# A change to a kernel

A Trainium2 kernel in raw Bass for eight cores. Each change is traced through the code before it is run; then its result is given, and at the end why.

## The inputs

From the reference program:

~~~python
D_MODEL = 1024
BATCH = 8
SEQ = 2048
DEPTH = 2
MEM_LEN = 256
POOL_GROUPS = 4
POOL_GROUP_DIM = D_MODEL // 16
POOL_WIDTH = POOL_GROUPS * POOL_GROUP_DIM
POOL_WINDOWS = (2, 4, 8, 16)
FOX_HEADS = 8
FOX_HEAD_DIM = 64
FOX_WIDTH = FOX_HEADS * FOX_HEAD_DIM
Q_BLOCK = 128
SGU_GROUPS = 4
SGU_GROUP_DIM = D_MODEL // 16
SGU_WIDTH = SGU_GROUPS * SGU_GROUP_DIM
SGU_CHUNK = 128
N_BRANCH = 3
OFF_A = 0
OFF_Q = OFF_A + POOL_WIDTH
OFF_K = OFF_Q + FOX_WIDTH
OFF_V = OFF_K + FOX_WIDTH
OFF_F = OFF_V + FOX_WIDTH
OFF_C = OFF_F + FOX_HEADS
OFF_G = OFF_C + 2 * SGU_WIDTH
N_IN = OFF_G + N_BRANCH * D_MODEL
XATTN_HEADS = 4
XATTN_HEAD_DIM = D_MODEL // XATTN_HEADS
D_FF = 4 * D_MODEL
EPS = 1e-6
NEG = -1e30
kernel_name = "hybrid_pool_fox_sgu_gated_block"
def setup_inputs(seed: int = 0) -> dict:
    key = jax.random.key(seed)
    ks = jax.random.split(key, 24)
    L, D = DEPTH, D_MODEL
    nrm = lambda k, shape, fan_in: jax.random.normal(k, shape, jnp.float32) * (fan_in ** -0.5)
    gain = lambda k, shape: 1.0 + 0.05 * jax.random.normal(k, shape, jnp.float32)
    b_forget = jnp.linspace(1.0, 6.0, FOX_HEADS, dtype=jnp.float32)[None, :] + 0.1 * jax.random.normal(ks[3], (L, FOX_HEADS), jnp.float32)
    return {
        "x": jax.random.normal(ks[0], (BATCH, SEQ, D), jnp.float32),
        "mem": jax.random.normal(ks[1], (BATCH, MEM_LEN, D), jnp.float32),
        "norm_mix_g": gain(ks[2], (L, D)),
        "w_in": nrm(ks[4], (L, D, N_IN), D),
        "b_forget": b_forget,
        "pool_w": nrm(ks[5], (L, POOL_GROUPS, POOL_GROUP_DIM, POOL_GROUP_DIM), POOL_GROUP_DIM),
        "pool_scale": gain(ks[6], (L, POOL_WIDTH)),
        "sgu_norm_g": gain(ks[7], (L, SGU_WIDTH)),
        "sgu_w": nrm(ks[8], (L, SGU_GROUPS, SGU_CHUNK, SGU_CHUNK), SGU_CHUNK),
        "sgu_b": gain(ks[9], (L, SGU_GROUPS, SGU_CHUNK)),
        "w_branch_a": nrm(ks[10], (L, POOL_WIDTH, D), POOL_WIDTH),
        "w_branch_b": nrm(ks[11], (L, FOX_WIDTH, D), FOX_WIDTH),
        "w_branch_c": nrm(ks[12], (L, SGU_WIDTH, D), SGU_WIDTH),
        "b_gate": 0.01 * jax.random.normal(ks[13], (L, N_BRANCH * D), jnp.float32),
        "w_out": nrm(ks[14], (L, D, D), D),
        "norm_xattn_g": gain(ks[15], (L, D)),
        "norm_mem_g": gain(ks[16], (L, D)),
        "w_xq": nrm(ks[17], (L, D, D), D),
        "w_xkv": nrm(ks[18], (L, D, 2 * D), D),
        "w_xo": nrm(ks[19], (L, D, D), D),
        "norm_ffn_g": gain(ks[20], (L, D)),
        "w_ff1": nrm(ks[21], (L, D, D_FF), D),
        "w_ff2": nrm(ks[22], (L, D_FF, D), D_FF),
        "final_norm_g": gain(ks[23], (D,)),
    }
~~~

## The kernel

This version passes the check below. Parts that the changes do not touch are left out, as marked.

~~~python
import numpy as np
from contextlib import ExitStack
import concourse.bass as bass
import concourse.mybir as mybir
from concourse.bass_utils import run_bass_kernel_spmd
F32 = mybir.dt.float32
BF16 = mybir.dt.bfloat16
AF = mybir.ActivationFunctionType
ALU = mybir.AluOpType
D = 1024
S = 2048
DEPTH = 2
MEM = 256
TT = 512
NTT = S // TT
OFF_A, OFF_Q, OFF_K, OFF_V, OFF_F, OFF_C, OFF_G = 0, 256, 768, 1280, 1792, 1800, 2312
N_IN = 5384
EPS = 1e-6
VPL = 61
NV = VPL * DEPTH + 8
C_ID, C_U, C_INV, C_NEG, NCST = 0, 128, 256, 288, 416
NWS = 7
PAGE = 256
NHC = 4
COLUMNS = {"proj": 2048, "f": 2048, "p1": 2048, "gv": 2048, "gu": 2048, "kv": 2048, "p2": 512, "mix": 600, "turn": 560, "nmm": 512, "wo": 4096,
           "mg": 1024, "mh": 1024, "xs": 8192, "xd": 2048, "xo": 4096, "ff1": 4096}
class Sig:
    def __init__(self, name):
        self.name, self.sem, self.n, self.at = name, None, 0, {}
    def up(self, event, by=1):
        self.n += by
        self.at[event] = self.n
        return by
class Eng:
    def __init__(self, h, dry):
        self.h, self.dry, self.past = h, dry, {}
    def wait_ge(self, sig, event):
        if self.dry:
            return
        v = sig.at[event]
        if self.past.get(sig.name, 0) < v:
            self.past[sig.name] = v
            self.h.wait_ge(sig.sem, v)
class Dry:
    def nothing(self, *a, **k):
        return self
# ... lines 47 to 49 left out
    def __init__(self, items, free=None):
        self.items, self.turn, self.got = list(items), 0, {}
        self.free = {} if free is None else free
    def take(self, user, sig, event):
        i = self.items[self.turn % len(self.items)]
        self.turn += 1
        self.got[user] = (i, self.free.get(i))
        self.free[i] = (sig, event)
class Sigs:
    def __init__(self):
        self.every = []
        def s(name):
            self.every.append(Sig(name))
            return self.every[-1]
# ... lines 64 to 71 left out
        self.prob, self.acopy, self.pacopy = s("prob"), s("acopy"), s("pacopy")
        self.half, self.tanh, self.gvcopy, self.vrs = s("half"), s("tanh"), s("gvcopy"), s("vrs")
        self.kvcopy, self.sig, self.gcopy, self.hcopy = s("kvcopy"), s("sig"), s("gcopy"), s("hcopy")
        self.xprob, self.xln, self.xrden, self.relu = s("xprob"), s("xln"), s("xrden"), s("relu")
# ... lines 76 to 81 left out
        self.cube, self.inner, self.gelu, self.gsq = s("cube"), s("inner"), s("gelu"), s("gsq")
        self.wcm, self.vscaled, self.mixb, self.mixed = s("wcm"), s("vscaled"), s("mixb"), s("mixed")
        self.gated, self.added, self.merged = s("gated"), s("added"), s("merged")
        self.x, self.xpn, self.hid = s("x"), s("xpn"), s("hid")
# ... lines 86 to 90 left out
        self.vecs, self.cst, self.wf, self.wbd, self.wsg, self.sgb = s("vecs"), s("cst"), s("wf"), s("wbd"), s("wsg"), s("sgb")
        self.rows = [[s("rows%d_%d" % (hc, t)) for t in range(NTT)] for hc in range(NHC)]
        self.mem = s("mem")
        self.xsave = [s("xsave%d" % t) for t in range(NTT)]
        self.out = s("out")
def build(n_layers=DEPTH):
    nc = bass.Bass("TRN2", target_bir_lowering=False)
    def din(name, shape):
        return nc.dram_tensor(name, list(shape), F32, kind="ExternalInput").ap()
# ... lines 100 to 118 left out
    outT = nc.dram_tensor("outT", [8, 128, S], F32, kind="ExternalOutput").ap()
    xs_t = nc.dram_tensor("xsave", [8, 128, S], F32).ap()
    total = nc.sbuf_top - nc.sbuf_base - 128
    outer = ExitStack()
    outer.enter_context(nc.sbuf_tensor("slab", [128, total], mybir.dt.uint8))
    base0 = nc.sbuf_base - total
    ps = outer.enter_context(nc.psum_tensor("ps", [128, 8, 512], F32))
    names = {}
    top = [(base0 + PAGE - 1) // PAGE * PAGE]
    def at(name, shape, dt, place):
        names[name] = names.get(name, -1) + 1
        return nc.alloc_sbuf_tensor_at("%s%d" % (name, names[name]), list(shape), dt, offset=place)
    def size(shape, dt):
        n = int(np.prod(shape[1:])) * (4 if dt == F32 else 2)
        return (n + PAGE - 1) // PAGE * PAGE
    def new(name, shape, dt):
        place = top[0]
        top[0] += size(shape, dt)
        assert top[0] <= base0 + total, (name, top[0] - base0 - total)
        return at(name, shape, dt, place)
    class Area:
        def __init__(self, start, n):
            self.at, self.end = start, start + n
        def put(self, name, shape, dt):
            place = self.at
            self.at += size(shape, dt)
            assert self.at <= self.end, (name, self.at - self.end)
            return at(name, shape, dt, place)
    XR = top[0]
    top[0] += 65536
    A = new("A", [128, 8, S], BF16)
    MR = top[0]
    top[0] += 32768
    CR = top[0]
    top[0] += 32768
    WS = top[0]
# ... lines 155 to 158 left out
    TB = top[0]
# ... lines 160 to 183 left out
    MT = xa.at
# ... lines 185 to 206 left out
    wsg = at("wsg", [128, 4, 128], F32, mr.at - 2048)
    wcm = mr.put("wcm", [128, 4, 128], BF16)
    bT = mr.put("bT", [128, 2, 128], F32)
    mg = at("mg", [128, 8, S], BF16, MR)
# ... lines 211 to 220 left out
    G = at("G", [128, 8, D], BF16, CR)
    H = at("H", [128, 8, D], BF16, CR + 16384)
# ... lines 223 to 225 left out
    def col(i):
        return vecs[:, i:i + 1]
    def cols(t):
        return slice(t * TT, (t + 1) * TT)
    def at3(a, c):
        return a.rearrange("p (a c) -> p a c", c=c)
# ... lines 232 to 235 left out
        def __init__(self, items, oldest=False):
            self.last = 0
            self.items, self.turn, self.oldest = [i if isinstance(i, tuple) else (i,) for i in items], 0, oldest
# ... lines 239 to 261 left out
    def begin_loads():
        while wanted and slots:
            name = wanted.pop(0)
            w_at[name] = slots.pop(0)
            plan.append(("load", name))
            if name[0] == "qkv" and name[3] == 1 and name[1:3] == (0, 0):
                plan.append(("wf", 0))
            if name[0] == "qkv" and name[3] == 2:
                for which in range(3):
                    plan.append(("load2", name[:3] + (which,)))
    def want(name, pieces, done, after=()):
        w_src[name] = (pieces, after)
        ending[done[0]] = (name, done[1], done[2])
        wanted.append(name)
    def step(*what):
        if what[0] == "free":
            held.discard(what[1])
            return
        plan.append(what)
        if what in ending:
            name, sig, event = ending[what]
            slots.append((w_at[name][0], (sig, event)))
            begin_loads()
    def steps(*whats):
        for what in whats:
            step(*what)
    def cols256(src, q):
        return [(slice(0, 8), slice(0, 256), src[:, q * 256:q * 256 + 256])]
    def norm(n, src, gcol, dst, ready, ring, tw=TT, pair=(), dst_free=()):
        norm_of[n] = (src, gcol, dst, ready, tw, pair, dst_free, 4 if pair else 8)
        ring_of[n] = ring
        Rsr.take(n, s.normed, (n, 7))
    def nsq(n, lo=0, hi=8):
        pair = norm_of[n][5]
        for i in range(lo, hi):
            if pair:
                Tr.take(("nsq", n, i), s.gsum if pair[i // 2] == "pool" else s.dsum, (n, i // 2))
                step("nsq", n, i)
            else:
                Sqr.take((n, i), s.pnorm, (n, i))
                step("nsq", n, i)
    def nadd(n, lo, hi):
        for j in range(lo, hi):
            Sqr.take((n, j), s.pnorm, (n, j))
            step("nadd", n, j)
    def nmm(n, lo=0, hi=None):
        if lo == 0 and n in ring_of:
            take(ring_of[n], ("norm", n), s.rstd, n)
            held.add(bank["norm", n][0])
        for j in range(lo, norm_of[n][7] if hi is None else hi):
            step("nmm", n, j)
    def nend(n):
        step("nrs", n)
        held.discard(bank["norm", n][0])
        ended[bank["norm", n][0]] = len(plan)
        for dc in range(8):
            step("nout", n, dc)
    def sides(n):
        if norm_of[n][5]:
            units = [(3.4, lambda: nsq(n, 0, 2))] + [(3.4, lambda i=i: (nadd(n, i - 1, i), nsq(n, 2 * i, 2 * i + 2))) for i in (1, 2, 3)]
            units += [(3.4, lambda: nadd(n, 3, 4)), (4, lambda: nmm(n, 0, 4))]
        else:
            units = [(1.6, lambda: nsq(n, 0, 2)), (1.6, lambda: nsq(n, 2, 4))]
            units += [(1.6, lambda i=i: (nmm(n, i, i + 1), nsq(n, i + 4, i + 5) if i < 4 else None)) for i in range(8)]
        def mean():
            step("nrs", n)
            held.discard(bank["norm", n][0])
            ended[bank["norm", n][0]] = len(plan)
        return units + [(0, mean)] + [(2 if dc else 6, lambda dc=dc: step("nout", n, dc)) for dc in range(8)]
# ... lines 331 to 344 left out
    def weight(groups):
        return sum(f[0] for f in groups)
    PAIR = ("pool", "dve", "pool", "dve")
    def work(a):
        n = 0
        for st in plan[a:]:
            if st[0] == "score":
                n += 2 * (512 - max(0, st[4] - 4 * st[3]) * 128)
            elif st[0] == "value":
                n += 2 * 72 * (4 - max(0, st[4] - 4 * st[3]))
            elif st[0] == "ff2":
                n += 8 * st[6]
            else:
                n += COLUMNS.get(st[0], 0)
        return n / 1000
    def mix_norm(l, t, ring):
        n = ("mix", l, t)
        if l == 0:
            ready, free = [(s.xin[t][dc], "first") for dc in range(8)], []
        else:
            ready = [(s.x, ("ff2", l - 1, 3, dc, t, 0)) for dc in range(8)]
            free = [(s.ff1, (l - 1, 3, 3, 1, t))]
        norm(n, lambda dc: xt[t][:, dc, :], l * VPL, lambda dc: A[:, dc, cols(t)], ready, ring,
             pair=PAIR if l else (), dst_free=free)
        return n
    def x_norm(what, l, t, ring, pair):
        n = (what, l, t)
        if what == "xat":
            ready, gcol, free = [(s.x, ("wo", l, dc, t)) for dc in range(8)], l * VPL + 36, (s.gate, (l, 7, t, 2))
        else:
            ready, gcol, free = [(s.x, ("xo", l, dc, t)) for dc in range(8)], l * VPL + 52, (s.xscore, (l, t, 3))
        norm(n, lambda dc: xt[t][:, dc, :], gcol, lambda dc: A[:, dc, cols(t)], ready, ring, pair=pair, dst_free=[free])
        return n
    def qkv(l, hc, t, ring, parts="qkv"):
        def one(what):
            e = (l, hc, t)
            take(ring, (what,) + e, {"q": s.qdone, "k": s.kcopy if hc == 0 else s.kdone, "v": s.vdone}[what], e)
            return [[("proj", what, l, hc, t, 0)], [("proj", what, l, hc, t, 1)]], []
        return [(2, lambda what=what: one(what)) for what in parts]
    def forget(l, t):
        def one():
            etr.take((l, t), s.frow, (l, t))
            take(fb, ("f", l, t), s.flog, (l, t))
            return [[("f", l, t, 0)], [("f", l, t, 1), ("flog", l, t)]], [[], [], [("fhi", l, t)], [], [("fmid", l, t)], [], [("flo", l, t), ("rows", l, 0, t)]]
        return [(2, one)]
    def pooling(l):
        def one(fc, t):
            take(fb, ("p1", l, fc, t), s.acopy, (l, fc, t))
            dtr.take((l, fc, t), s.pwbd, (l, fc, t))
            return [[("p1", l, fc, t, 0)], [("p1", l, fc, t, 1)]], [[], [("psum", l, fc, t)], [], [], [("pdiff", l, fc, t)], [], [], [lambda: two(fc, t)]]
        def two(fc, t):
            take(fb, ("p2", l, fc, t), s.pacopy, (l, fc, t))
            step("p2", l, fc, t)
            ended[fb.last] = len(plan)
        return [(2, lambda fc=fc, t=t: one(fc, t)) for fc in range(2) for t in range(NTT)]
    def gelu(e):
        take(fb, e, s.half, e)
        Tr.take(("t1",) + e, s.gelu, e)
        Tr.take(("t2",) + e, s.gelu, e)
    def gate_v(l):
        def one(cp):
            e = ("gv", l, cp)
            gelu(e)
            return [[e + (0,)], [e + (1,), ("half",) + e]], [[("cube",) + e], [], [("tanh",) + e], [("gelu",) + e], [("gvsq", l, cp)]]
        return [(2, lambda cp=cp: one(cp)) for cp in range(8)]
    def gate_u(l):
        def one(fc, t):
            e = ("gu", l, fc, t)
            gelu(e)
            return [[e + (0,)], [e + (1,), ("half",) + e]], [[("cube",) + e], [], [("tanh",) + e], [("gelu",) + e]]
        return [(2, lambda fc=fc, t=t: one(fc, t)) for fc in range(2) for t in range(NTT)]
    def mixes(l):
        def one(fc, t):
            e = ("mix", l, fc, t)
            take(fb, e, s.mixb, e)
            Tr.take(e, s.mixed, e[1:])
            return [[e]], []
        return [(1, lambda fc=fc, t=t: one(fc, t)) for fc in range(2) for t in range(NTT)]
    def kvs(l):
        def one(i):
            take(fb, ("kv", l, i), s.kvcopy, (l, i))
            return [[("kv", l, i, 0)], [("kv", l, i, 1)]], []
        return [(2, lambda i=i: one(i)) for i in range(8)]
    def mem_norm(l, flow):
        n = ("mem", l, 0)
        norm_of[n] = (lambda dc: mT[:, dc, :], l * VPL + 44, lambda dc: hm[:, dc, :], [(s.mem, l)] * 8, MEM, PAIR, [], 4)
        def sums():
            take(fb, ("norm", n), s.rstd, n)
            Rsr.take(n, s.normed, (n, 7))
            nmm(n, 0, 4)
            step("nrs", n)
            ended[fb.last] = len(plan)
        def begin():
            at = flow.beat + 2
            for i in range(4):
                flow.behind.setdefault(at + i, []).append(lambda i=i: (nsq(n, 2 * i, 2 * i + 2), nadd(n, i, i + 1)))
            flow.behind.setdefault(at + 7, []).append(sums)
            for dc in range(8):
                flow.behind.setdefault(at + 10 + dc, []).append(("nout", n, dc))
        return [(0, [begin])]
    def one_step(*what):
        return [(0, [what])]
    def both(a, c):
        out, k = [], 0
        for i, f in enumerate(a):
            while k < len(c) and k * len(a) < i * len(c):
                out.append(c[k])
                k += 1
            out.append(f)
        return out + c[k:]
    class Flow:
        def __init__(self):
            self.beat, self.behind, self.jobs, self.pieces, self.pooled = 0, {}, [], [], 0
            self.given, self.bank = set(), 0
        def add(self, jobs):
            self.jobs += jobs
        def left(self):
            return len(self.pieces) + sum(n for n, _ in self.jobs)
        def piece(self):
            while not self.pieces and self.jobs and not self.jobs[0][0]:
                self.do(self.jobs.pop(0)[1])
            if not self.pieces:
                if not self.jobs:
                    return
                pieces, lags = self.jobs.pop(0)[1]()
                self.bank = fb.last
                self.pieces = [(p, lags if p is pieces[-1] else None) for p in pieces]
            p, lags = self.pieces.pop(0)
            steps(*p)
            self.given.update(p)
            if lags is None:
                return
            ended[self.bank] = len(plan)
            at = self.beat + 1
            if p and p[-1][0] == "p1":
                at = max(at, self.pooled)
                self.pooled = at + 3
            for k, lag in enumerate(lags):
                self.behind.setdefault(at + k, []).extend(lag)
        def next(self):
            self.beat += 1
            self.do(self.behind.pop(self.beat, ()))
        def do(self, whats):
            for what in whats:
                if isinstance(what, tuple):
                    step(*what)
                else:
                    what()
        def finish(self):
            while self.pieces or self.jobs:
                self.piece()
                self.next()
            while self.behind:
                self.next()
    def attention(l, flow, jobs):
        done = 0
        blocks = [(hc, Qi, kj) for hc in range(NHC) for Qi in range(NTT) for kj in range(4 * Qi + 4)]
        per = len(blocks) // NHC
        def cost(b):
            nq = 4 - max(0, b[2] - 4 * b[1])
            return nq * 0.4
        for i in range(len(blocks) + 2):
            if i < len(blocks):
                if i == 0:
                    total = sum(cost(b) for b in blocks) + 2.05 * (flow.left() + sum(n for part in jobs for n, _ in part))
                    pace = total / len(blocks)
                if i % per == 0:
                    flow.add(jobs[i // per])
                    while ("proj", "v", l, i // per, 3, 1) not in flow.given and i:
                        flow.piece()
                hc, Qi, kj = blocks[i]
                take(pairs, ("score", l, hc, Qi, kj), s.prob, (l, hc, Qi, kj))
                pbr.take((l, hc, Qi, kj), s.value, (l, hc, Qi, kj))
                step("score", l, hc, Qi, kj)
                done += cost(blocks[i])
            last = i >= 2 and blocks[i - 2][2] == 4 * blocks[i - 2][1] + 3
            if not last:
                flow.next()
            first = 2 <= i < len(blocks) and blocks[i - 2][2] == 0
            while flow.left() and (i >= len(blocks) or done + 1 < pace * (i + 1) + 1.5 * first):
                flow.piece()
                done += 2.05
                if i >= len(blocks):
                    break
            if i >= 2:
                hc, Qi, kj = blocks[i - 2]
                if kj == 0:
                    take(acc, ("acc", l, hc, Qi), s.tail, (l, hc, Qi))
                step("value", l, hc, Qi, kj)
                if last:
                    onr.take((l, hc, Qi), s.turned, (l, hc, Qi))
                    step("tail", l, hc, Qi)
                    def turn(e=(l, hc, Qi)):
                        take(fb, ("turn",) + e, s.ao, e)
                        step("turn", *e)
                        ended[fb.last] = len(plan)
                    if i <= len(blocks):
                        flow.behind.setdefault(flow.beat + 3, []).append(turn)
                        flow.next()
        flow.finish()
    def loads(l):
        x2 = [(s.xin[0][2], "first")] if l == 0 else []
        x3 = [(s.xin[3][7], "first")] if l == 0 else []
        for pair in range(2):
            for which in range(3):
                e = ("qkv"[which], l, 2 * pair + 1, 3)
                want(("qkv", l, pair, which), [which, pair], (("proj",) + e + (1,), s.pqkv, e), x3 if pair else x2)
            if pair == 0:
                want(("gv", l), cols256(w_in[l, :, OFF_C + 256:], 0), (("gv", l, 7, 1), s.pgate_v, (l, 7)), x3)
        want(("pool", l), cols256(w_in[l, :, OFF_A:], 0), (("p1", l, 1, 3, 1), s.ppool, (l, 1, 3)))
        for i in range(4):
            want(("kv", l, i), cols256(w_xkv[l], i), (("kv", l, i, 1), s.pkv, (l, i)))
        want(("gu", l), cols256(w_in[l, :, OFF_C:], 0), (("gu", l, 1, 3, 1), s.pgate_u, (l, 1, 3)))
        for i in range(4, 8):
            want(("kv", l, i), cols256(w_xkv[l], i), (("kv", l, i, 1), s.pkv, (l, i)))
        for jp in range(4):
            for br in range(3):
                e = (l, 2 * jp + 1, 3, br)
                want(("g", l, jp, br), cols256(w_in[l, :, OFF_G + br * 1024:], jp), (("gate",) + e, s.gate, e))
            c = slice(jp * 256, jp * 256 + 256)
            e = (l, 2 * jp + 1, 3, 2)
            want(("b", l, jp), [(slice(0, 2), slice(0, 256), w_ba[l, :, c]), (slice(2, 6), slice(0, 256), w_bb[l, :, c]),
                                (slice(6, 8), slice(0, 256), w_bc[l, :, c])], (("branch",) + e, s.branch, e))
        for q in range(4):
            e = (l, 3, 2 * q + 1)
            want(("wo", l, q), cols256(w_out[l], q), (("wo",) + e, s.pout, e))
        for hh in range(4):
            e = (l, hh, 3)
            want(("mg", l, hh), [(slice(0, 2), slice(0, 1024), w_xqT[l, hh * 256:hh * 256 + 256, :])], (("mg",) + e, s.pg, e))
        for hh in range(4):
            e = (l, hh, 1, 1)
            want(("mh", l, hh), [(slice(0, 2), slice(0, 1024), w_xo[l, hh * 256:hh * 256 + 256, :])], (("mh",) + e, s.ph, e))
        for fg in range(4):
            for q in range(4 if fg < 3 else 2):
                e = (l, fg, q, 1, 3)
                want(("w1", l, fg, q), cols256(w_ff1[l, :, fg * 1024:], q), (("ff1",) + e, s.ff1, e))
            for q in range(4 if fg < 3 else 0):
                e = (l, fg, 2 * q + 1, 3, 0)
                want(("w2", l, fg, q), cols256(w_ff2[l, fg * 1024:(fg + 1) * 1024], q), (("ff2",) + e + (TT,), s.ff2, e))
        begin_loads()
    def mixer(l):
        flow = Flow()
        def run_with(jobs, units):
            flow.add(jobs)
            count = flow.left()
            def one():
                flow.piece()
                flow.next()
            weave([(2.05, one)] * count, units, 2)
        if l == 0:
            n = mix_norm(0, 0, fb)
            for i in range(8):
                nsq(n, i, i + 1)
                nmm(n, i, i + 1)
            nend(n)
            step("consts")
            run_with(qkv(l, 0, 0, low4) + forget(l, 0), sides(mix_norm(0, 1, fb)))
            step("init", l, 1)
            run_with(qkv(l, 1, 0, low4, "qk") + qkv(l, 0, 1, low4) + qkv(l, 1, 0, low4, "v") + forget(l, 1), sides(mix_norm(0, 2, fb)))
            run_with(qkv(l, 1, 1, low4) + qkv(l, 0, 2, low4) + forget(l, 2), sides(mix_norm(0, 3, fb)))
        else:
            run_with(qkv(l, 0, 0, low4) + forget(l, 0) + qkv(l, 1, 0, low4, "qk") + qkv(l, 0, 1, low4) + forget(l, 1), sides(mix_norm(l, 3, fb)))
            step("init", l, 1)
            run_with(qkv(l, 1, 0, low4, "v") + qkv(l, 1, 1, low4) + qkv(l, 0, 2, low4) + forget(l, 2), [])
        step("mload", l)
        run_with(qkv(l, 1, 2, low4) + qkv(l, 0, 3, low4) + forget(l, 3), [])
        def allqkv(hc, t0=0, t1=NTT):
            return [f for t in range(t0, t1) for f in qkv(l, hc, t, fb)]
        def rows(hc):
            return [f for t in range(NTT) for f in one_step("rows", l, hc, t)]
        more = one_step("wf", l + 1) if l + 1 < n_layers else []
        pool_ = pooling(l)
        jobs = [rows(1) + allqkv(1, 3) + mem_norm(l, flow) + one_step("gvw", l) + one_step("init", l, 2)
                + one_step("poolw", l) + one_step("wcm", l) + both(allqkv(2), pool_[:3] + gate_v(l) + kvs(l)[:4]) + rows(2) + more
                + one_step("vrs", l), [],
                pool_[3:5] + both(allqkv(3), pool_[5:]) + rows(3), both(kvs(l)[4:], gate_u(l) + mixes(l))]
        attention(l, flow, jobs)
        step("xback", l)
        for j in range(8):
            for t in range(NTT):
                for br in range(3):
                    e = (l, j, t, br)
                    take(every8, ("gate",) + e, s.sig, e)
                    Txr.take(("gate",) + e, s.added if br == 1 else s.merged, (l, j, t))
                    step("gate", *e)
                if j == t == 0:
                    take(every8, ("turn", l, 3, 3), s.ao, (l, 3, 3))
                    step("turn", l, 3, 3)
                for br in range(3):
                    e = (l, j, t, br)
                    take(every8, ("branch",) + e, s.gated, e)
                    step("branch", *e)
                step("merge", l, j, t)
    def cross(l):
        def wo(t, ring, lo=0, hi=8):
            for j in range(lo, hi):
                take(ring, ("wo", l, t, j), s.x, ("wo", l, j, t))
                step("wo", l, t, j)
        def mem_g(hh):
            for dp in range(4):
                take(every8, ("mg", l, hh, dp), s.gcopy, (l, hh, dp))
                step("mg", l, hh, dp)
        def mem_h(hh):
            for mc in range(2):
                for n in range(2):
                    take(every8, ("mh", l, hh, mc, n), s.hcopy, (l, hh, mc, n))
                    step("mh", l, hh, mc, n)
        def wos(t, ring):
            return [(4.1, lambda j=j: wo(t, ring, j, j + 1)) for j in range(8)]
        def gs(hh):
            return [(4.2, lambda: mem_g(hh))]
        def hs(hh):
            return [(4.1, lambda: mem_h(hh))]
        wo(0, every8)
        w1, w2 = wos(1, every8), wos(2, every8)
        weave(gs(0) + w1[:2] + gs(1) + w1[2:4] + gs(2) + w1[4:6] + gs(3) + w1[6:], sides(x_norm("xat", l, 0, every8, PAIR)))
        weave(hs(0) + w2[:3] + hs(1) + w2[3:6] + hs(2) + w2[6:] + hs(3), sides(x_norm("xat", l, 1, every8, PAIR)))
        step("xback3", l)
        def xs(t, hh):
            e = (l, t, hh)
            take(pairs, ("xs",) + e, s.xprob, e)
            if t == 0:
                Tr.take(("xs",) + e, s.xout, (l, 0, 7))
                i, free = Tr.got[("xs",) + e]
                xp_at[e] = (pxt[i], free)
            else:
                pxr.take(e, s.xout, (l, t, 7))
                i, free = pxr.got[e]
                xp_at[e] = (pxm[i], free)
            step("xs", *e)
        def xd(t, two):
            take(acc, ("xd", l, t, two), s.xpn, (l, t, 2 * two + 1))
            step("xd", l, t, two)
        def xo(t, lo=0, hi=8):
            for j in range(lo, hi):
                take(xob, ("xo", l, t, j), s.x, ("xo", l, j, t))
                step("xo", l, t, j)
        def xss(t, *hhs):
            return [(8.2, lambda hh=hh: xs(t, hh)) for hh in hhs]
        def xds(t, two):
            return [(2, lambda: xd(t, two))]
        def xos(t, lo=0, hi=8):
            return [(4.1, lambda j=j: xo(t, j, j + 1)) for j in range(lo, hi)]
        def xns(t, hh):
            return [(0, lambda: step("xn", l, t, hh))]
        w3 = wos(3, xob)
        weave(xss(0, 0, 1) + w3[:2] + xds(0, 0) + w3[2:3] + xss(0, 2) + xns(0, 0) + w3[3:4] + xns(0, 1) + w3[4:5] + xss(0, 3) + w3[5:6]
              + xds(0, 1) + w3[6:], sides(x_norm("xat", l, 2, xob, ())))
        for t in range(1, NTT):
            units, k = (sides(x_norm("xat", l, 3, pairs, ())), 2) if t == 1 else (sides(x_norm("ffn", l, t - 2, pairs, PAIR)), 5)
            weave(xss(t, 0) + (xds(t - 1, 1) if t > 1 else []) + xss(t, 1) + xns(t - 1, 2) + xns(t - 1, 3) + xss(t, 2) + xds(t, 0), units[:k])
            xp = xos(t - 1)
            weave(xp[:4] + xns(t, 0) + xp[4:6] + xns(t, 1) + xp[6:], units[k:])
            xs(t, 3)
        xd(3, 1)
    def channel(l):
        last = l + 1 == n_layers
        if not last:
            loads(l + 1)
        def ff1(fg, q, jj, t, ring):
            e = (l, fg, q, jj, t)
            take(ring, ("ff1",) + e, s.relu, e)
            (Tfr if fg == 0 else Tr).take(("ff1",) + e, s.hid, e)
            step("ff1", *e)
        def ff1_tile(fg, t, ring, lo=0, hi=8):
            for k in range(lo, hi):
                ff1(fg, k // 2, k % 2, t, ring)
        def ff2(fg, j, t, c0=0, w=TT):
            take(every8, ("ff2", l, fg, j, t, c0), s.x, ("ff2", l, fg, j, t, c0))
            step("ff2", l, fg, j, t, c0, w)
        def xo(t, lo=0, hi=8):
            for j in range(lo, hi):
                take(xob, ("xo", l, t, j), s.x, ("xo", l, j, t))
                step("xo", l, t, j)
        def ff1s(fg, t, ring, lo=0, hi=8):
            return [(4.1, lambda k=k: ff1(fg, k // 2, k % 2, t, ring)) for k in range(lo, hi)]
        def ff2s(fg, t, c0=0, w=TT):
            return [(8 * w / 1000, lambda j=j: ff2(fg, j, t, c0, w)) for j in range(8)]
        xos = [(4.1, lambda j=j: xo(3, j, j + 1)) for j in range(8)]
        f0 = ff1s(0, 0, low4)
        weave(f0[:2] + [(0, lambda: step("xn", l, 3, 2))] + f0[2:3] + [(0, lambda: step("xn", l, 3, 3))] + f0[3:4] + xos, sides(x_norm("ffn", l, 2, low4, PAIR)))
        weave(f0[4:] + ff1s(0, 1, low7), sides(x_norm("ffn", l, 3, seven, PAIR)))
        ff1_tile(0, 2, low7)
        ff1_tile(0, 3, every8)
        for j in range(8):
            for t in range(NTT):
                ff2(0, j, t)
        tord = [(jj, t) for t in range(NTT - 1) for jj in range(2)] + [(jj, NTT - 1) for jj in range(2)]
        for fg in (1, 2):
            for q in range(4):
                for jj, t in tord:
                    ff1(fg, q, jj, t, every8)
                if fg == 1 and q < 3:
                    steps(("loadc", l, 2 * q), ("loadc", l, 2 * q + 1))
            for j in range(8):
                for t in range(NTT):
                    ff2(fg, j, t)
        def after_norm(t, c0, w):
            if not last:
                return mix_norm(l + 1, t, every8)
            n = ("fin", t, c0)
            part = lambda dc: xt[t][:, dc, c0:c0 + w]
            norm(n, part, VPL * DEPTH, part, [(s.x, ("ff2", l, 3, dc, t, c0)) for dc in range(8)], every8, tw=w, pair=PAIR if w == TT else ())
            return n
        ff1_tile(3, 0, every8)
        for t in range(NTT):
            units = []
            if t >= 1:
                if not last:
                    step("save", l, t - 1)
                units = sides(after_norm(t - 1, 0, TT))
            if t + 1 < NTT or not last:
                weave((ff1s(3, t + 1, every8) if t + 1 < NTT else []) + ff2s(3, t), units)
                if units and last:
                    step("store", t - 1, 0, TT)
            else:
                weave(ff2s(3, t, 0, 256) + ff2s(3, t, 256, 128), units)
                step("store", t - 1, 0, TT)
                weave(ff2s(3, t, 384, 128), sides(after_norm(t, 0, 256)))
                step("store", t, 0, 256)
                for c0 in (256, 384):
                    weave([], sides(after_norm(t, c0, 128)))
                    step("store", t, c0, 128)
        if not last:
            step("save", l, NTT - 1)
    step("init", 0, 0)
    loads(0)
    for l in range(n_layers):
        if l:
            step("init", l, 0)
        mixer(l)
        cross(l)
        channel(l)
    def tensor_program(h, dry):
        e = Eng(h, dry)
        mm = h.matmul
        def freed(user):
            for sig, event in bank[user][1]:
                e.wait_ge(sig, event)
            return bank[user][0]
        def weights(name):
            i = w_at[name][0]
            e.wait_ge(s.w[i], name)
            return i
        for st in plan:
            k = st[0]
            if k == "nmm":
                n, j = st[1:]
                src, gcol, dst, ready, tw, pair, free, kk = norm_of[n]
                b = freed(("norm", n)) if j == 0 else bank["norm", n][0]
                e.wait_ge(s.ones, 0)
                if pair:
                    e.wait_ge(s.gsum if pair[j] == "pool" else s.dsum, (n, j))
                else:
                    e.wait_ge(s.square, (n, j))
                mm(ps[:, b, 0:tw], lhsT=ones_bf[:, :], rhs=sq[Sqr.got[n, j][0]][:, 0:tw], start=j == 0,
                   stop=j == kk - 1).then_inc(s.pnorm.sem, s.pnorm.up((n, j)))
            elif k == "proj":
                what, l, hc, t, half = st[1:]
                name = ("qkv", l, hc // 2, "qkv".index(what))
                i = w_at[name][0]
                e.wait_ge(s.w2nd[i] if hc % 2 else s.w[i], name)
                w = wsq[i]
                b = freed((what, l, hc, t)) if half == 0 else bank[what, l, hc, t][0]
                if what != "v":
                    for dc in range(4 * half, 4 * half + 4):
                        e.wait_ge(s.normed, (("mix", l, t), dc))
                        m = mm(ps[:, b, :], lhsT=w[:, hc % 2, dc, :], rhs=A[:, dc, cols(t)], start=dc == 0, stop=dc == 7)
                else:
                    e.wait_ge(s.normed, (("mix", l, t), 7))
                    for cc in (2 * half, 2 * half + 1):
                        for dc in range(8):
                            m = mm(ps[:, b, cc * 128:(cc + 1) * 128], lhsT=A[:, dc, t * TT + cc * 128:t * TT + cc * 128 + 128],
                                   rhs=w[:, hc % 2, dc, :], start=dc == 0, stop=dc == 7)
                if half == 1:
# ... lines 820 to 829 left out
            elif k == "score":
# ... lines 831 to 835 left out
                e.wait_ge(s.kcopy if hc == 0 else s.kdone, (l, hc, kj // 4))
                e.wait_ge(s.rows[hc][Qi], l)
                e.wait_ge(s.rows[hc][kj // 4], l)
                if diag:
                    e.wait_ge(s.const, 0)
# ... lines 841 to 903 left out
            elif k == "mix":
                l, fc, t = st[1:]
                b = freed(st)
                e.wait_ge(s.wcm, l)
                e.wait_ge(s.vscaled, l)
                for cc in range(4):
                    for gi in range(2):
                        m = mm(ps[gi * 64:gi * 64 + 64, b, cc * 128:cc * 128 + 128],
                               lhsT=gvb[:, t * 4 + cc, (2 * fc + gi) * 64:(2 * fc + gi) * 64 + 64], rhs=wcm[:, 2 * fc + gi, :],
                               start=True, stop=True, tile_position=(0, gi * 64))
                m.then_inc(s.pmix.sem, s.pmix.up((l, fc, t)))
# ... lines 915 to 1021 left out
    def scalar_program(h, dry):
        e = Eng(h, dry)
        act = h.activation
        def freed(got):
            if got[1] is not None:
                e.wait_ge(*got[1])
            return got[0]
        e.wait_ge(s.ones, 0)
        act(out=rstd[0][:, 0:1], in_=ones_bf[:, 0:1], func=AF.Ln, scale=1.0, bias=0.0)
        for st in plan:
# ... lines 1032 to 1116 left out
            elif k == "gvsq":
                l, cp = st[1:]
                e.wait_ge(s.gsq, (l, cp))
                act(out=gvb[:, 2 * cp:2 * cp + 2, :].rearrange("p a c -> p (a c)"), in_=gv[:, :], func=AF.Identity, scale=1.0,
                    bias=0.0).then_inc(s.gvcopy.sem, s.gvcopy.up((l, cp)))
            elif k == "vrs":
                l = st[1]
                e.wait_ge(s.gsq, (l, 7))
                act(out=rs16[:, :], in_=ss[:, :], func=AF.Ln, scale=1.0 / 256, bias=EPS).then_inc(s.vrs.sem, s.vrs.up((l, 0)))
                e.wait_ge(s.vrs, (l, 0))
                act(out=rs16[:, :], in_=rs16[:, :], func=AF.Exp, scale=-0.5, bias=0.0).then_inc(s.vrs.sem, s.vrs.up((l, 1)))
            elif k == "kv" and st[3] == 1:
                l, i, _ = st[1:]
# ... lines 1130 to 1168 left out
    def vector_program(h, dry):
        e = Eng(h, dry)
        tt, stt, ts, copy = h.tensor_tensor, h.scalar_tensor_tensor, h.tensor_scalar, h.tensor_copy
        def freed(got):
            if got[1] is not None:
                e.wait_ge(*got[1])
            return got[0]
# ... lines 1176 to 1182 left out
        for st in plan:
# ... lines 1184 to 1302 left out
            elif k == "gelu":
# ... lines 1304 to 1314 left out
                if u[0] == "gv":
# ... lines 1316 to 1320 left out
                    a.then_inc(s.gsq.sem, s.gsq.up(u[1:]))
            elif k == "vrs":
                l = st[1]
                e.wait_ge(s.gvcopy, (l, 7))
                e.wait_ge(s.vrs, (l, 1))
                for c in range(16):
                    a = ts(out=gvb[:, c, :], in0=gvb[:, c, :], scalar1=rs16[:, c:c + 1], scalar2=None, op0=ALU.mult, op1=ALU.bypass)
                a.then_inc(s.vscaled.sem, s.vscaled.up(l))
            elif k == "wcm":
                l = st[1]
                e.wait_ge(s.wsg, l)
                e.wait_ge(s.const, 0)
                tt(out=wcm[:, :, :], in0=wsg[:, :, :], in1=umat[:, :].unsqueeze(1).broadcast_to([128, 4, 128]),
                   op=ALU.mult).then_inc(s.wcm.sem, s.wcm.up(l))
                e.wait_ge(s.wcm, l)
            elif k == "mix":
                l, fc, t = st[1:]
# ... lines 1338 to 1392 left out
    def gpsimd_program(h, dry):
# ... lines 1394 to 1396 left out
        def alone(sig, event):
            if mine[0] is not None:
                e.wait_ge(*mine[0])
            mine[0] = (sig, event)
        for st in plan:
            k = st[0]
            if k == "init":
                l, i = st[1:]
                if i == 0 and l:
# ... lines 1406 to 1440 left out
            elif k == "wf":
# ... lines 1442 to 1446 left out
                h.dma_start(out=wf1[:, :, :], in_=w_f[l].rearrange("p (kc n) -> p kc n", n=8)).then_inc(s.wf.sem, s.wf.up(l, 16))
            elif k == "poolw":
                l = st[1]
                e.wait_ge(s.const, 0)
# ... lines 1451 to 1471 left out
                def shifted(dst, src, by, keep, i):
                    alone(s.gpool, u + (i,))
                    h.tensor_tensor(out=dst[:, 16 - keep:16 + TT], in0=src[:, 16 - keep:16 + TT], in1=src[:, 16 - keep - by:16 + TT - by],
                                    op=ALU.add).then_inc(s.gpool.sem, s.gpool.up(u + (i,)))
# ... lines 1476 to 1487 left out
    def sync_program(h, dry):
        e = Eng(h, dry)
        dma = h.dma_start
        def first(t):
            for dc in range(8):
                dma(out=xt[t][:, dc, :], in_=xT[dc, :, cols(t)]).then_inc(s.xin[t][dc].sem, s.xin[t][dc].up("first", 16))
# ... lines 1494 to 1502 left out
        def back(l, t):
            for dc in range(8):
                if l:
                    e.wait_ge(s.xsave[t], l - 1)
                dma(out=xt[t][:, dc, :], in_=(xs_t if l else xT)[dc, :, cols(t)]).then_inc(s.xin[t][dc].sem, s.xin[t][dc].up((l, "back"), 16))
        for st in plan:
            k = st[0]
            if k == "rows":
                l, hc, t = st[1:]
                e.wait_ge(s.frow, (l, t))
# ... lines 1513 to 1515 left out
                for hi in range(2):
                    hh = 2 * hc + hi
                    for to, r in ((qT[hc][hi], 64), (kT[hc][hi], 67)):
                        dma(out=to[r:r + 3, cols(t)], in_=P3[hh:hh + 65:32, cols(t)]).then_inc(s.rows[hc][t].sem, s.rows[hc][t].up(l, 16))
            elif k == "gvw":
                l = st[1]
                if l:
# ... lines 1523 to 1562 left out
    with ExitStack() as es:
        for sig in s.every:
            if sig.at:
                sig.sem = es.enter_context(nc.semaphore("s_" + sig.name))
        block = es.enter_context(nc.Block())
        @block.tensor
        def _(h):
            tensor_program(h, False)
        @block.scalar
        def _(h):
            scalar_program(h, False)
        @block.vector
        def _(h):
            vector_program(h, False)
        @block.gpsimd
        def _(h):
            gpsimd_program(h, False)
        @block.sync
        def _(h):
            sync_program(h, False)
# ... lines 1583 to 1601 left out
    def fm(a):
        a = np.asarray(a, np.float32)
        return a.reshape(-1, 128).T
# ... lines 1605 to 1642 left out
def core_inputs(inp, b):
    x = np.asarray(inp["x"], np.float32)[b]
    m = np.asarray(inp["mem"], np.float32)[b]
    return {
        "xT": np.ascontiguousarray(x.T).reshape(8, 128, S),
        "memT": np.ascontiguousarray(m.T).reshape(8, 128, MEM),
    }
_NC_CACHE = {}
# ... lines 1651 to 1666 left out
~~~

## The check

Each version is built for the chip and then run in the instruction-level simulator with its race detector on. The run must end, and the outputs must be finite and agree with the reference within bounds. A version can fail by a data race, a semaphore race, a deadlock, NaN or inf, wrong values, a read of memory that it has not written, or a refusal by the build. The simulator fills memory that was never written with NaN and refuses most reads of bytes that still belong to an earlier tile.

## Change 1, to the kernel above

~~~diff
--- before.py
+++ after.py
@@ -600,11 +600,13 @@
             step("consts")
             run_with(qkv(l, 0, 0, low4) + forget(l, 0), sides(mix_norm(0, 1, fb)))
             step("init", l, 1)
+            step("gvw", l)
             run_with(qkv(l, 1, 0, low4, "qk") + qkv(l, 0, 1, low4) + qkv(l, 1, 0, low4, "v") + forget(l, 1), sides(mix_norm(0, 2, fb)))
             run_with(qkv(l, 1, 1, low4) + qkv(l, 0, 2, low4) + forget(l, 2), sides(mix_norm(0, 3, fb)))
         else:
             run_with(qkv(l, 0, 0, low4) + forget(l, 0) + qkv(l, 1, 0, low4, "qk") + qkv(l, 0, 1, low4) + forget(l, 1), sides(mix_norm(l, 3, fb)))
             step("init", l, 1)
+            step("gvw", l)
             run_with(qkv(l, 1, 0, low4, "v") + qkv(l, 1, 1, low4) + qkv(l, 0, 2, low4) + forget(l, 2), [])
         step("mload", l)
         run_with(qkv(l, 1, 2, low4) + qkv(l, 0, 3, low4) + forget(l, 3), [])
@@ -614,8 +616,8 @@
             return [f for t in range(NTT) for f in one_step("rows", l, hc, t)]
         more = one_step("wf", l + 1) if l + 1 < n_layers else []
         pool_ = pooling(l)
-        jobs = [rows(1) + allqkv(1, 3) + mem_norm(l, flow) + one_step("gvw", l) + one_step("init", l, 2)
-                + one_step("poolw", l) + one_step("wcm", l) + both(allqkv(2), pool_[:3] + gate_v(l) + kvs(l)[:4]) + rows(2) + more
+        jobs = [rows(1) + allqkv(1, 3) + mem_norm(l, flow) + one_step("wcm", l) + one_step("init", l, 2)
+                + one_step("poolw", l) + both(allqkv(2), pool_[:3] + gate_v(l) + kvs(l)[:4]) + rows(2) + more
                 + one_step("vrs", l), [],
                 pool_[3:5] + both(allqkv(3), pool_[5:]) + rows(3), both(kvs(l)[4:], gate_u(l) + mixes(l))]
         attention(l, flow, jobs)
~~~

### Trace

1. The diff, hunk by hunk.
 - Hunk 1, layer 0 branch: `step("gvw", l)` enters directly after `step("init", l, 1)`. It touches the sync queue, `wsg` (signal `s.wsg`) and, by the names, the SGU bias with `s.sgb`.
 - Hunk 1, layer 1 branch: the same step, before the run holding `forget(l, 2)`.
 - Hunk 2: `gvw` leaves `jobs[0]`. `wcm` moves from behind `poolw` to in front of `("init", l, 2)`. It touches DVE's `wcm` and reads `wsg` and `umat`.
 - No tile, shape or bank changes.

2. Count and pairing. `gvw` is still planned once per layer, so `s.wsg.up(l, 16)`, if written in the style of `s.wf.up(l, 16)`, still gives 16 and then 32. The sync body is partly left out. The consumer has `e.wait_ge(s.wsg, l)` before `tt(out=wcm[:, :, :], in0=wsg[:, :, :], ...)`. The producer is now planned before `mload`, and the consumer inside `attention`, so the pairing holds. Layer 1's DMA cannot mix its partial increments with layer 0's: DVE's layer 0 wait for 16 comes long before layer 1's step, with `mix`, `merge` and the FFN between them.

3. Does moving `wcm` change an engine's order? `one_step` has count 0, and `piece` runs `while not self.pieces and self.jobs and not self.jobs[0][0]`. The mem_norm start, `wcm`, `init 2` and `poolw` therefore fall together, with no matmul piece between. `init` and `poolw` are printed in the GpSimd program and `wcm` in the DVE program. Their relative position changes neither of those queues as far as printed. `mem_norm`'s `begin` only files callbacks at `flow.beat + 2` and later, and `wcm` remains behind that registration and ahead of them. `s.const` is still waited for. This closes.

4. What lies under `wsg`? `wsg = at("wsg", [128, 4, 128], F32, mr.at - 2048)`: 4*128*4 = 2048 bytes, the tail of whatever was put just before `wcm`. That earlier put is left out. A 2048-byte candidate is `gv`: `gvsq` copies `gv[:, :]` into two 256-wide rows, hence 512 elements, 2048 bytes if F32. `gv` is first written by `gelu` for `gate_v`, planned after `wcm`. DVE does `wcm` and then `e.wait_ge(s.wcm, l)`, so its read of `wsg` ends before its later `gelu` writes. Under that layout an earlier load in layer 0 meets no live data. If the tail is instead a forget temporary, layer 0's early load could race unless the hidden body waits. The printed lines do not settle which.

5. Layer 1: can the early DMA overwrite layer 0 data? `mg` spans the whole of `MR`, 8*2048*2 = 32768 bytes, and FFN hidden tiles may use it too. The body has an `if l:` whose waits are left out. An independent order also exists. Before the new step, the plan contains `forget(1, 0)` with its `("rows", l, 0, t)` seven beats after the f projection, and several more projections follow (3+1 for `qkv` q/k/v and f, then more), so `rows(1, 0, 0)` is on the sync queue first. It does `e.wait_ge(s.frow, (l, t))`.

6. `frow(1, 0)` follows the f matmul of layer 1, which is behind every layer 0 `ff2` in the plan. The Trainium skill's TensorE page states that MATMULs start and complete in program order, so those PE reads of `MR` are over. `gv` and `wsg` of layer 0 were read before the `mix` steps, which precede `merge` and all of the FFN. The bias read by layer 0's DVE `mix` also precedes them. Layer 1 therefore closes without needing the hidden waits for these uses.

7. Could the early step block the sync queue for ever? Layer 0 has no wait from `if l:`. In layer 1, waits on layer 0 events come from instructions earlier in the plan. Behind `gvw` stand `mload` and further `rows`. Even a hidden wait on `frow(l, 3)` would need projections, not those rows: `score` is the printed consumer of `s.rows`, and attention begins later. No cycle is visible.

8. Do other consumers of `wcm` change? PE `mix` has `e.wait_ge(s.wcm, l)` and `e.wait_ge(s.vscaled, l)`, both untouched. `wcm` is rewritten in layer 1 after the `s.wsg` wait, whose DMA follows the order in steps 5 and 6, so older PE reads are finished.

9. Weighing. No fault is established. The riskiest new access is layer 0's earlier write of the 2048 bytes below `wcm`. Its consumer is closed by `e.wait_ge(s.wsg, l)`, but the earlier occupant's identity is unseen, which leaves a data race as the main alternative. In layer 1, `e.wait_ge(s.frow, (l, t))` together with PE order covers it. The forecast is a pass, with that reservation.

Verdict before the run: it passes the check (chance of passing: 69 in 100).

### Result

The version passed the check. It also gave the right result on a Trainium2 chip.

## Why change 1 passed

A near version failed with a data race:

~~~text
RaceCondition: Single-core race (core 0)
WRITE(gv0_131) without proper synchronization with prior op WRITE(wsg0_132) that updates s_wsg to 16, but this WRITE only waited on s_wsg >= 0. The prior op is SDMA packets on HWDGE queue of SP (qSPDynamicHW) engines 0,1,2,3,4,5,6,7,8,9,10,11,12,13,14,15 (#74 on engine 0).
Prior Instruction I-25271 :  SP DMACopy out=[dt.float32@wsg0_132_set:[[512, 128], [1, 512]]] in=[dt.float32@sgu_wT_set:[[512, 128], [1, 512]]] queue=qSPDynamicHW mode=Copy oob_is_err=True cce_op=AluOpType.bypass single_packet=False ant_dge_precooked=True  update:S[s_wsg]+=16
[cut]
~~~

From that version to this one:

~~~diff
--- before.py
+++ after.py
@@ -601,4 +601,5 @@
             run_with(qkv(l, 0, 0, low4) + forget(l, 0), sides(mix_norm(0, 1, fb)))
             step("init", l, 1)
+            step("gvw", l)
             run_with(qkv(l, 1, 0, low4, "qk") + qkv(l, 0, 1, low4) + qkv(l, 1, 0, low4, "v") + forget(l, 1), sides(mix_norm(0, 2, fb)))
             run_with(qkv(l, 1, 1, low4) + qkv(l, 0, 2, low4) + forget(l, 2), sides(mix_norm(0, 3, fb)))
@@ -606,4 +607,5 @@
             run_with(qkv(l, 0, 0, low4) + forget(l, 0) + qkv(l, 1, 0, low4, "qk") + qkv(l, 0, 1, low4) + forget(l, 1), sides(mix_norm(l, 3, fb)))
             step("init", l, 1)
+            step("gvw", l)
             run_with(qkv(l, 1, 0, low4, "v") + qkv(l, 1, 1, low4) + qkv(l, 0, 2, low4) + forget(l, 2), [])
         step("mload", l)
@@ -615,7 +617,7 @@
         more = one_step("wf", l + 1) if l + 1 < n_layers else []
         pool_ = pooling(l)
-        jobs = [rows(1) + allqkv(1, 3) + mem_norm(l, flow) + one_step("gvw", l) + one_step("init", l, 2)
+        jobs = [rows(1) + allqkv(1, 3) + mem_norm(l, flow) + one_step("wcm", l) + one_step("init", l, 2)
                 + one_step("poolw", l) + both(allqkv(2), pool_[:3] + gate_v(l) + kvs(l)[:4]) + rows(2) + more
-                + one_step("vrs", l) + one_step("wcm", l), [],
+                + one_step("vrs", l), [],
                 pool_[3:5] + both(allqkv(3), pool_[5:]) + rows(3), both(kvs(l)[4:], gate_u(l) + mixes(l))]
         attention(l, flow, jobs)
~~~

`wsg` is placed at `mr.at - 2048` and holds 4*128*4 = 2048 bytes. The near version's message, a write of `gv0` against the DMA write of `wsg0`, shows that `gv` overlaps those bytes. The line that writes `gv` is left out, but the `gelu` branch of the DVE program raises `s.gsq`, and `gvsq` waits for `s.gsq` before it reads `gv`, so the writer is taken to be DVE. The place that could break is therefore the first DVE write of `gv` in `gate_v`.

What keeps it right is `one_step("wcm", l)`, which stands in `jobs[0]` before `both(allqkv(2), pool_[:3] + gate_v(l) + kvs(l)[:4])`. In the DVE program the `wcm` step runs `e.wait_ge(s.wsg, l)`, reads `wsg`, then runs `e.wait_ge(s.wcm, l)`. Every later `gelu` write of `gv` on that queue comes after the DMA has landed and after the read has finished.

The near version had `one_step("wcm", l)` after `one_step("vrs", l)`, hence after `gate_v`. DVE wrote `gv` without having waited for the DMA: the message says "only waited on s_wsg >= 0", while the DMA raises `s_wsg` to 16. The earlier `gvw` merely gives the load more time; the wait in `wcm` supplies the order. The DMA page gives the rule: only the full completion count shows that the data has landed.

The trace in hindsight. The forecast was right. Step 4 decided it: `wcm` waits and reads before DVE's later `gelu` writes. It offered `gv` as the occupant only as a candidate; the message confirms that overlap.

Steps 2, 4, 5 and 7 leaned on the left-out sync body. The layer 1 order in steps 5 and 6 also assumes that the hidden `frow` producer follows the f matmul.

The doubt in steps 4 and 9 about an earlier occupant of the bytes is settled for the simulator's detector, which found no race; the chip gave the right result in its run.

To carry over. When a load into bytes shared with another tile is moved, check that the step that waits for the load and reads it still precedes the other tile's first write, and that a wait or an explicit drain puts that write behind the finished read, as `e.wait_ge(s.wcm, l)` does here.
